# A change to a kernel

A Trainium2 kernel in raw Bass. Each change is traced through the code before it is run; then its result is given, and at the end why.

## The inputs

From the reference program:

~~~python
D_MODEL = 1024
BATCH = 1
SEQ = 1024
DEPTH = 2
N_MIXERS = 2
PLE_DIM = 256
ROPE_THETA = 10000.0
NORM_EPS = 1e-6
Q_BLOCK = 128
MLA_HEADS = 8
MLA_Q_RANK = 256
MLA_KV_RANK = 256
MLA_NOPE_DIM = 128
MLA_ROPE_DIM = 64
MLA_V_DIM = 128
MLA_WIDTH = MLA_HEADS * MLA_V_DIM
MLA_SPLITS = [MLA_Q_RANK, MLA_Q_RANK + MLA_KV_RANK, MLA_Q_RANK + MLA_KV_RANK + MLA_ROPE_DIM]
MLA_IN = MLA_Q_RANK + MLA_KV_RANK + MLA_ROPE_DIM + MLA_WIDTH
DSA_HEADS = 8
DSA_KV_HEADS = 2
DSA_HEAD_DIM = 128
DSA_WIDTH = DSA_HEADS * DSA_HEAD_DIM
IDX_HEADS = 8
IDX_DIM = 64
TOPK_MAX = 256
DSA_SIZES = [DSA_WIDTH, DSA_KV_HEADS * DSA_HEAD_DIM, DSA_KV_HEADS * DSA_HEAD_DIM,
             IDX_HEADS * IDX_DIM, IDX_DIM, IDX_HEADS, DSA_WIDTH]
DSA_SPLITS = [int(v) for v in np.cumsum(DSA_SIZES)[:-1]]
DSA_IN = int(sum(DSA_SIZES))
N_MLA_LAYERS = (DEPTH + 1) // 2
N_DSA_LAYERS = DEPTH // 2
kernel_name = "hybrid_mla_dsa_gated_ple"
_drawn_inputs = setup_inputs
def setup_inputs(seed: int = 0) -> dict:
    key = jax.random.key(seed)
    ks = jax.random.split(key, 20)
    def w(k, shape, fan_in):
        return jax.random.normal(k, shape, jnp.float32) * (fan_in ** -0.5)
    def gain(k, shape):
        return 1.0 + 0.02 * jax.random.normal(k, shape, jnp.float32)
    x = jax.random.normal(ks[0], (BATCH, SEQ, D_MODEL), jnp.float32)
    p = jax.random.normal(ks[1], (DEPTH, BATCH, SEQ, PLE_DIM), jnp.float32)
    offset = jax.random.randint(ks[2], (BATCH, 1), 0, 1024, dtype=jnp.int32)
    positions = jnp.arange(SEQ, dtype=jnp.int32)[None, :] + offset
    return {
        "x": x,
        "p": p,
        "positions": positions,
        "norm_in": gain(ks[3], (DEPTH, D_MODEL)),
        "mla_w_in": w(ks[4], (N_MLA_LAYERS, D_MODEL, MLA_IN), D_MODEL),
        "mla_q_norm": gain(ks[5], (N_MLA_LAYERS, MLA_Q_RANK)),
        "mla_kv_norm": gain(ks[6], (N_MLA_LAYERS, MLA_KV_RANK)),
        "mla_w_uq": w(ks[7], (N_MLA_LAYERS, MLA_Q_RANK, MLA_HEADS * (MLA_NOPE_DIM + MLA_ROPE_DIM)), MLA_Q_RANK),
        "mla_w_uk": w(ks[8], (N_MLA_LAYERS, MLA_KV_RANK, MLA_HEADS, MLA_NOPE_DIM), MLA_KV_RANK),
        "mla_w_uv": w(ks[9], (N_MLA_LAYERS, MLA_KV_RANK, MLA_HEADS, MLA_V_DIM), MLA_KV_RANK),
        "mla_w_out": w(ks[10], (N_MLA_LAYERS, MLA_WIDTH, D_MODEL), MLA_WIDTH),
        "dsa_w_in": w(ks[11], (N_DSA_LAYERS, D_MODEL, DSA_IN), D_MODEL),
        "dsa_w_out": w(ks[12], (N_DSA_LAYERS, DSA_WIDTH, D_MODEL), DSA_WIDTH),
        "ple_w_proj": w(ks[13], (DEPTH, PLE_DIM, D_MODEL), PLE_DIM),
        "ple_norm": gain(ks[14], (DEPTH, D_MODEL)),
        "ple_w_gate": w(ks[15], (DEPTH, D_MODEL, D_MODEL), D_MODEL),
        "final_norm": gain(ks[16], (D_MODEL,)),
    }
def setup_inputs(seed=0):
    import zlib
    import numpy as np
    out = dict(_drawn_inputs(seed))
    spreads = {}
    factors = {'norm_in': 8.0,
     'mla_q_norm': 8.0,
     'mla_kv_norm': 8.0,
     'ple_norm': 78.048,
     'final_norm': 23.399}
    for name, (base, spread) in spreads.items():
        noise = np.random.default_rng([zlib.crc32(name.encode()), seed]).standard_normal(out[name].shape)
        drawn = base * np.exp(spread * noise) if base else spread * noise
        out[name] = __import__('jax').numpy.asarray(drawn.astype(out[name].dtype))
    for name, factor in factors.items():
        out[name] = (out[name] * factor).astype(out[name].dtype)
    return out
~~~

## The kernel

This version passes the check below. Parts that the changes do not touch are left out, as marked.

~~~python
from contextlib import ExitStack
import numpy as np
import concourse.bass as bass
from concourse import mybir
ALU = mybir.AluOpType
ACT = mybir.ActivationFunctionType
F32 = mybir.dt.float32
F32R = mybir.dt.float32r
U32 = mybir.dt.uint32
I32 = mybir.dt.int32
AX_X = mybir.AxisListType.X
P = 128
S = 1024
D = 1024
T = S // P
KD = D // P
CW = 512
HEADS = 8
RANK = 256
NOPE, ROPE_D = 128, 64
MLA_SCALE = float(np.float32((NOPE + ROPE_D) ** -0.5))
HD = 128
# ... lines 23 to 26 left out
IDX_SCALE = float(IDX_DIM ** -0.5)
# ... lines 28 to 33 left out
HALF = HD // 2
# ... lines 35 to 38 left out
ACT_TILES = [5, 6, 7]
# ... lines 40 to 44 left out
RAW_SLOTS = 3
# ... lines 46 to 53 left out
FIRST_AT = {3: 0, 4: 1, 5: 2, 6: 3, 7: 4}
# ... lines 55 to 69 left out
        ("gate", "gate1", 0, CW, 0), ("gate", "gate1", CW, CW, 1)],
}
RES = ["ring0", "ring1", "headW"]
CHUNKS = [(lay, i) + c for lay in (0, 1) for i, c in enumerate(SEQ[lay])]
# ... lines 74 to 83 stand in the diff
    steps, now = [], {n: 0 for n in DMA_SEMS + PLAIN_SEMS}
    bank_free = {b: [] for b in range(8)}
    ring_at = {"A": 0, "B": 0}
    read_by = {}
    granules = [0]
    def add(kind, incs=None, ring=None, jobs=0, freed=None, wide=False, **kw):
        s = Step()
        s.kind, s.before = kind, dict(now)
        for n, k in (incs or {}).items():
            now[n] += k * (16 if n in DMA_SEMS else 1)
        s.after = dict(now)
        s.n = dict(kw)
        s.banks, s.free = [], []
        for j in range(jobs):
            if wide:
                first = (ring_at[ring] + 1) // 2 * 2 % 4
                ring_at[ring] = first + 2
                first += 4 if ring == "B" else 0
                banks = [first, first + 1]
            else:
                banks = [ring_at[ring] % 4 + (4 if ring == "B" else 0)]
                ring_at[ring] += 1
            need = {}
            for b in banks:
                for n, v in bank_free[b]:
                    need[n] = max(need.get(n, 0), v)
            s.banks.append(banks[0])
            s.free.append(sorted(need.items()))
            for b in banks:
                bank_free[b] = [(n, s.before[n] + j + 1) for n in freed]
        steps.append(s)
        return s
    def w(chunk, d, shared=False):
        lay, i, name, src, c0, n, buf = chunk
# ... lines 118 to 120 left out
        first = (lay, i) == (0, 0)
        done = "w0" if first or shared and d % 2 else "w"
        ld = "first_ld%d" % FIRST_AT[g] if g in FIRST_AT else "raw_ld%d" % (g % RAW_SLOTS)
# ... lines 124 to 151 left out
    def split4(src, slot, ready, cols=CW, **kw):
        return add("split4", {"b_full": 1, "hi": 1, "lo": 1}, ring="B", jobs=1, freed=["lo"],
                   src=src, slot=slot, ready=ready, cols=cols, **kw)
# ... lines 155 to 157 left out
        at = [c[:2] for c in CHUNKS].index((lay, i)) + 1
# ... lines 159 to 167 left out
        bank_free[s.banks[0]] = [("xadd", now["xadd"] + m + 1)]
        wo_banks[m] = s.banks[0]
    def proj(lay, i, job, freed, incs, **kw):
        c = chunk_of(lay, i)
        half = kw.pop("half", {"z": job // 4, "kpe": job, "kiwi": job}.get(c[2]))
        kw.setdefault("m", job % 4 if c[2] == "z" else 0)
        tiles = [job] if half is None else range(4 * half, 4 * half + 4)
        if "parts" not in kw:
            kw["parts"] = None
        begun = kw.get("begun")
        s = add("proj", dict(incs, a_full=1), ring=kw.pop("ring", "A"), jobs=0 if begun is not None else 1, freed=freed,
                lay=lay, chunk=i, name=c[2], cols=c[5],
                buf=c[6], job=job, half=half, w_ready=[w_after[(lay, i, d)] for d in range(KD)],
                act=max(lo_at[("act", t)] for t in tiles), **kw)
        if begun is not None:
            s.banks, s.free = [begun], [[]]
        read_by[RES[c[6]]] = ("a_full", s.after["a_full"])
        return s
# ... lines 186 to 195 left out
    def z_chunk(lay, i, base, prefetch=True, extra=None):
        for job in range(8):
# ... lines 198 to 210 left out
    def rope_job(lay, i, job, slot, extra_inc=None, **kw):
        inc = {"rot_in": 1, "rot": 1}
        inc.update(extra_inc or {})
        return proj(lay, i, job, ["rot"], inc, slot=slot, **kw)
# ... lines 215 to 222 left out
    first = chunk_of(0, 0)
# ... lines 224 to 243 left out
        group.append(c_job(t, group=group, parts=x_parts[0], tok=first_sums))
# ... lines 245 to 247 left out
    c_job(4, ring="B", group=None, parts=x_parts[1], tok=second_sums)
# ... lines 249 to 260 left out
    fk = [key_job(0, 1, job).after["fk"] for job in range(2)]
# ... lines 262 to 268 left out
        elif k in (4, 5):
# ... lines 270 to 332 left out
    z_chunk(0, 3, CW, prefetch=False, extra=z0_extra)
# ... lines 334 to 336 left out
    def s_step(lay, h, qb, q_ready, first=False, z_done=None, mask=None):
# ... lines 338 to 341 left out
        return dict(lay=lay, ps=n % 3, qb=qb, bank=s.banks[0], nb=s.after["nb"])
# ... lines 343 to 345 left out
        jobs = qb // 4 + 1
# ... lines 347 to 357 left out
    def hproj(h, names, first=0):
# ... lines 359 to 384 left out
        lo = {}
# ... lines 386 to 414 left out
        lo[7] = t_step(0, h, order[7], *pn[7])
# ... lines 416 to 430 left out
    add_at, cut_lo, sums_at, summed = {}, {0: [], 1: []}, {}, {}
    def sq_unit(n, half):
        first = sq_n.get(half, 0) == 0
        sq_n[half] = (sq_n.get(half, 0) + 1) % KD
        slot = sq_n["slot"] % 2
# ... lines 436 to 441 left out
        sums_at[half] = s.after["tok_rs"]
# ... lines 443 to 463 left out
        group, last = [], {}
# ... lines 465 to 468 left out
        for k, (j, half, m) in enumerate(WO_JOBS):
# ... lines 470 to 505 left out
        ld = add("ph_load", {"ph_ld": 1}, half=half, reader=reader).after["ph_ld"]
# ... lines 507 to 511 left out
        ld = p_half(1, ("lo", now["lo"]))
        ph = p_cut(ld)
        ld = p_half(0, ("lo", ph))
        end = {}
        for k, (j, half, m) in enumerate(GATE_JOBS):
# ... lines 517 to 548 left out
    def tail1():
        gj = 9
        ppw, last = wo_stage(1, 7, "ple1")
# ... lines 552 to 560 left out
        n, fin = 0, None
        for j in range(2):
            for i, t in enumerate(GATE_TILES):
# ... lines 564 to 582 left out
                if j == 1:
                    if i:
                        add("store_out", {"out_st": 1}, t=GATE_TILES[i - 1], fin=fin)
                    fin = add("final", {"sq": 1, "rstd": 1, "fin": 1}, t=t, ready=q.after["xadd"],
# ... lines 587 to 595 left out
    def idx_scores(t, heads):
        keys = (t + 1) * P
        for h in heads:
            add("idx", {"b_full": 1, "relu": 1, "sc": 1}, ring=next_ring(), jobs=1, freed=["relu"],
                wide=keys > CW, t=t, h=h, keys=keys, q_ready=lo_at["kiT%d" % (t // 4)], q_ld=qi_ready[t],
                x2=now["x2_st"], gfree=read_by["G"])
    fk = [key_job(1, 0, 0, parts=cut_lo[0], gz_free=now["gr"]).after["fk"]]
# ... lines 603 to 609 stand in the diff
                          x2=now["x2_st"]).after["rot"]
    def qi_split(t, ring="B"):
        ld = "qi_ld%d" % (t % 2)
        s = add("qi_split", {"b_full": 1, "hi": 1, "lo": 1, ld: 4}, ring=ring, jobs=1, freed=["lo"], slot=t % 2, rot=rot[t])
        stack_read[t] = s.after["hi"]
        qi_ready[t] = s.after[ld]
    def kv_job(t, ring="A"):
        slot = t % 2
        rope_job(1, 2, t, slot, extra_inc={"st%d" % slot: 1, "vcopy": 1}, st_before=now["st%d" % slot], ring=ring,
                 rs=sums_at[t // 4])
# ... lines 620 to 632 left out
    fk.append(key_job(1, 0, 1, parts=cut_lo[1], gz_free=now["gr"]).after["fk"])
# ... lines 634 to 637 left out
    rots.append(key_back(1, 1, fk[1], rs=sums_at[1]).after["rot"])
# ... lines 639 to 646 left out
    for t in range(FULL + 1, T):
# ... lines 648 to 651 left out
        if t + 2 < T:
            qi_job(t + 2, next_ring())
        else:
            kv_job(t - T + 3, next_ring())
# ... lines 656 to 661 stand in the diff
            first = not now["cand"]
            st = add("bit", {"cand": 1 if first else 0, "tally": len(ACT_TILES)}, bit=bits.pop(0), first=first)
            for b in (6, 7):
                bank_free[b] = bank_free[b] + [("tally", st.after["tally"])]
            return st
# ... lines 667 to 671 left out
    for t in range(KV_EARLY, T):
        for job in range(KV_EARLY) if t == KV_EARLY else ():
            ahead(next_chunk(1, 2), job)
        ahead(next_chunk(1, 2), t)
        st = search_begin()
        kv_job(t)
# ... lines 678 to 698 stand in the diff
    k_ready, v_ready, early, p0_stored = {}, {}, [], []
    def v_prep(g, ld, act_free):
        s = add("v_split", {"hi": 1, "lo": 1}, g=g, ld=ld, act_free=act_free)
# ... lines 702 to 707 stand in the diff
            kind, incs, kw = after_bits.pop(0)
            add(kind, incs, **kw)
# ... lines 710 to 720 stand in the diff
            w(chunk_of(1, 7), k // 2 - 4)
        if k == 14:
            for qb in order[:2]:
                ps = att["n"] % 3
                early.append((0, qb, e_step(s_step(1, 0, qb, max(first_q["ready"], k_ready[0]), first=True, mask=mask_made[qb])), ps))
# ... lines 726 to 733 stand in the diff
    while after_bits:
        kind, incs, kw = after_bits.pop(0)
        add(kind, incs, **kw)
    read_by["G"] = ("found", now["found"])
    act_free = now["a_full"]
    ld = first_q["next"]
# ... lines 740 to 742 left out
        hh, g, lo = ready_pv.pop(0)
# ... lines 744 to 748 left out
        lo = t_step(1, hh, qq, pn, ps)
# ... lines 750 to 753 left out
    for h in range(HEADS):
        if h and h + 1 < HEADS:
            ld = t2_load("q", h + 1, rd)
        for i, qb in enumerate(order):
            if h == 0 and i >= 2:
                for t in MASKS[0:3] if i == 2 else [MASKS[i]]:
                    mask_made[t] = add("mask", {"mk": 1}, t=t, a_full=act_free, first=t == MASKS[0]).after["mk"]
            pv = bool(ready_pv) and i % 2 == 1
            if h or i >= 2:
# ... lines 763 to 768 stand in the diff
                    transposes()
                waiting.append((h, qb, e_step(args), ps))
            if pv and i != 3:
                outputs()
# ... lines 773 to 778 left out
            if i == 6 and h == 0:
# ... lines 780 to 782 left out
                rd = ("b_full", s.after["b_full"])
            if i == 6 and h == 1:
                rd = v_prep(1, ld2, act_free)
# ... lines 786 to 802 left out
def build(nc, x_t, in_cols, p, positions, w_in0, q_norm, kv_norm, w_uq, w_uk, w_uv, w_out0, w_in1, w_out1,
# ... lines 804 to 807 left out
    with ExitStack() as ctx:
# ... lines 809 to 811 left out
        ring = [sb("ring_hi", 2 * KD * CW, F32R), sb("ring_lo", 2 * KD * CW, F32R)]
# ... lines 813 to 820 left out
        xr = sb("xr", T * D)
        raw = sb("raw", RAW_SLOTS * CW)
        p0 = sb("p0", 1024)
        p1 = sb("p1", 1024)
        cs = sb("cs", 1024)
        t2 = sb("t2", 1024)
        gz = sb("gz", 1024)
        ident = sb("ident", P)
# ... lines 829 to 835 left out
        sem = {n: ctx.enter_context(nc.semaphore(n)) for n in DMA_SEMS + PLAIN_SEMS}
        z_dram = [nc.dram_tensor("z_scratch%d" % l, [D, S], F32, kind="Internal").ap() for l in range(2)]
        x2_dram = nc.dram_tensor("x2_scratch", [D, S], F32, kind="Internal").ap()
        q_dram = nc.dram_tensor("q_scratch", [S, D], F32, kind="Internal").ap()
        kv_dram = nc.dram_tensor("kv_scratch", [S, CW], F32, kind="Internal").ap()
# ... lines 841 to 844 left out
        rs = small[:, 16:24]
        lat_ms, lat_mean, lat_rs = small[:, 96:104], small[:, 104:112], small[:, 112:120]
        one = small[:, 120:121]
# ... lines 848 to 860 left out
        def bank(b, n=CW):
            return psum[:, b * CW:b * CW + n]
# ... lines 863 to 906 left out
        def pt_at(part, buf, kt, c0, n):
            at = PT0 + buf * 2048 + kt * 256 + c0
            return act[part][:, at:at + n]
        def pt_tiles(part, buf, qb, kt, kts):
            at = PT0 + buf * 2048 + kt * 256
# ... lines 912 to 915 left out
        def kT1(part, g, c0, n):
            at = (4 + c0 // CW) * S + g * CW + c0 % CW
            return act[part][:, at:at + n]
        def v1(part, g, c0, n):
            at = (6 + c0 // CW) * S + g * CW + c0 % CW
# ... lines 921 to 926 stand in the diff
            return (kpe, head_w)[slot][part][:, c0:c0 + n]
        def mask_at(t):
            if t < T - 1:
                return ring[0][:, KD * CW + SCORE_AT[t]:KD * CW + SCORE_AT[t + 1]]
# ... lines 931 to 976 left out
        def in4(ap):
            return ap.rearrange("p (a b) -> p a b", b=P)
# ... lines 979 to 993 left out
        def _(sp):
            for s in steps:
# ... lines 996 to 1002 left out
                    sp.dma_start(t2[:, 0:RANK], q_norm.partition_broadcast(P)).then_inc(sem["lat_ld"], 16)
                    sp.dma_start(t2[:, RANK:2 * RANK], kv_norm.partition_broadcast(P)).then_inc(sem["lat_ld"], 16)
# ... lines 1005 to 1009 left out
                    sp.wait_ge(sem["lo"], s.after["lo"])
# ... lines 1011 to 1017 left out
                    sp.wait_ge(sem["lo"], s.after["lo"])
# ... lines 1019 to 1023 left out
                                         ).then_inc(sem["qi_ld%d" % n["slot"]], 16)
                elif k == "pe_load":
                    sp.wait_ge(sem["pe_st0"], n["stored"][0])
                    sp.wait_ge(sem["pe_st1"], n["stored"][1])
                    sp.wait_ge(sem["a_full"], n["reader"])
# ... lines 1029 to 1036 left out
                    ld = sem[n["ld"]] if k == "w_first" else sem["raw_ld%d" % slot]
# ... lines 1038 to 1062 left out
                    sp.wait_ge(sem[n["reader"][0]], n["reader"][1])
                    sp.dma_start(gz[:], final_norm.partition_broadcast(P)).then_inc(sem["gain"], 16)
                elif k == "tables":
                    sp.wait_ge(sem["trig"], s.after["trig"])
                    sp.dma_start(cs_dram, cs[:]).then_inc(sem["cs_st"], 16)
                elif k == "cs_load":
                    sp.wait_ge(sem["xsum"], n["read"])
                    sp.wait_ge(sem["cs_st"], 16)
                    sp.dma_start(cs[:], cs_dram).then_inc(sem["cs_ld"], 16)
                elif k == "proj" and n["name"] == "z":
                    sp.wait_ge(sem["zs"], s.after["zs"])
                    f = n["base"] + (n["job"] % 4) * P
# ... lines 1075 to 1088 stand in the diff
                    sp.wait_ge(sem["z_st1"], n["stored"][1])
                    h = n["h"]
                    sp.dma_start(gz[:], z_dram[n["lay"]][h * P:(h + 1) * P, :]).then_inc(sem["z_ld"], 16)
                elif k == "xin":
                    sp.wait_ge(sem["b_full"], n["rows_free"])
# ... lines 1094 to 1096 left out
                        sp.wait_ge(sem["x2_st"], n["x2"])
                    src = x_t if n["lay"] == 0 else x2_dram
                    sp.dma_start(p1[:, n["slot"] * CW:(n["slot"] + 1) * CW],
                                 src[n["n"] * P:(n["n"] + 1) * P, n["half"] * CW:(n["half"] + 1) * CW]
                                 ).then_inc(sem["xin%d" % n["slot"]], 16)
                elif k == "ph_load":
                    sp.wait_ge(sem[n["reader"][0]], n["reader"][1])
                    sp.dma_start(t2[:].rearrange("p (r s) -> p r s", r=2),
                                 p[0].rearrange("(r p) s -> p r s", p=P)[:, :, n["half"] * CW:(n["half"] + 1) * CW]
                                 ).then_inc(sem["ph_ld"], 16)
                elif k == "p_load":
                    sp.wait_ge(sem[n["reader"][0]], n["reader"][1])
# ... lines 1109 to 1111 left out
                                 ).then_inc(sem["p_ld%d" % n["slot"]], 16)
                elif k == "save_x":
                    sp.wait_ge(sem["xadd"], n["ready"])
                    sp.dma_start(x2_dram[n["n"] * P:(n["n"] + 1) * P, n["half"] * CW:(n["half"] + 1) * CW],
                                 x_unit(n["n"], n["half"])).then_inc(sem["x2_st"], 16)
                elif k == "t2_load":
                    sp.wait_ge(sem[n["reader"][0]], n["reader"][1])
# ... lines 1119 to 1126 stand in the diff
                elif k == "k0_load":
                    sp.wait_ge(sem["st0"], n["stored"][0])
                    sp.wait_ge(sem["st1"], n["stored"][1])
                    sp.dma_start(p1[:].rearrange("p (t c) -> p t c", c=P),
                                 kv_dram[:, 0:P].rearrange("(t p) c -> p t c", p=P)).then_inc(sem["k0_ld"], 16)
                elif k == "store_out":
                    sp.wait_ge(sem["fin"], n["fin"])
                    t = n["t"]
                    sp.dma_start(out[t * P:(t + 1) * P, :].rearrange("p (d c) -> p d c", c=P), x_tile(t)).then_inc(sem["out_st"], 16)
            sp.wait_ge(sem["out_st"], total["out_st"])
# ... lines 1137 to 1139 left out
            def linked(ins):
                chain[0] += 1
                ins.then_inc(sem["pool_chain"], 1)
                pool.wait_ge(sem["pool_chain"], chain[0])
# ... lines 1144 to 1147 left out
                    nc.gpsimd.tensor_copy(ones_r[:], kpe[0][:, 0:P].bitcast(F32)).then_inc(sem["ones"], 1)
# ... lines 1149 to 1156 left out
                    nc.gpsimd.memset(minus_half, -0.5).then_inc(sem["consts"], 1)
                    pool.wait_ge(sem["consts"], 1)
# ... lines 1159 to 1162 left out
                        pool.wait_ge(sem[n["reader"][0]], n["reader"][1])
# ... lines 1164 to 1178 left out
                    pool.wait_ge(sem["w_hi"], s.after["w_hi"])
# ... lines 1180 to 1182 left out
                    pool.wait_ge(sem["pe_st0"], n["stored"][0])
                    pool.wait_ge(sem["pe_st1"], n["stored"][1])
                    nc.gpsimd.memset(t2[:, 0:S - P], 0.0)
                    nc.gpsimd.tensor_copy(t2[:, S - P:S], tri[:]).then_inc(sem["strip"], 1)
                elif k == "mask_first":
                    t = n["t"]
                    pool.wait_ge(sem["found"], s.before["found"])
                    nc.gpsimd.tensor_scalar(mask_first(t), score_at(t), -1.0, -NEG, ALU.add, ALU.mult).then_inc(sem["mk"], 1)
                elif k == "mask":
                    t = n["t"]
                    pool.wait_ge(sem["found"], s.before["found"])
                    if n["first"]:
                        pool.wait_ge(sem["a_full"], n["a_full"])
# ... lines 1196 to 1231 left out
        def _(act_e):
# ... lines 1233 to 1235 left out
            for s in steps:
# ... lines 1237 to 1311 left out
                elif k == "key_back" and n["lay"] == 0:
                    act_e.wait_ge(sem["b_full"], s.after["b_full"])
                    nc.scalar.activation(low_keys(n["job"]), in4(bank(s.banks[0]))[:, :, ROPE_D:2 * ROPE_D],
                                         ACT.Copy).then_inc(sem["k_low"], 1)
                elif k == "pe_split":
                    stored = "pe_st%d" % (n["t"] % 2)
                    if s.before[stored]:
                        act_e.wait_ge(sem[stored], s.before[stored])
                    act_e.wait_ge(sem["b_full"], s.after["b_full"])
                    nc.scalar.activation(turned_at(n["t"])[:, 0:CW].bitcast(F32R), bank(s.banks[0]), ACT.Copy,
                                         scale=MLA_SCALE).then_inc(sem["hi"], 1)
                elif k == "bit":
                    act_e.wait_ge(sem["cand"], s.after["cand"])
                    act_e.wait_ge(sem["lo"], s.before["lo"])
                    for t in ACT_TILES:
                        i = SEARCH.index(t)
                        if s.before["tally"] or t != ACT_TILES[0]:
                            act_e.wait_ge(sem["tally"], s.before["tally"] + ACT_TILES.index(t))
                        nc.scalar.activation(bank(6, (t + 1) * P), score_at(t), ACT.Sign,
                                             bias=u_cand.bitcast(F32)[:, i:i + 1], scale=-1.0,
                                             accum_out=cnt[:, i:i + 1]).then_inc(sem["tally"], 1)
                elif k == "sel":
                    t = n["t"]
                    i = SEARCH.index(t)
                    act_e.wait_ge(sem["thr"], 1)
                    if n["side_free"]:
                        act_e.wait_ge(sem["found"], n["side_free"])
                    nc.scalar.activation(side_at(t), score_at(t), ACT.Sign, bias=u_cand.bitcast(F32)[:, i:i + 1],
                                         scale=-1.0, accum_out=cnt[:, i:i + 1]).then_inc(sem["sgn"], 1)
                elif k == "proj":
                    name, b = n["name"], s.banks[0]
                    if name == "z":
                        slot = n["slot"]
                        at = gate_rows(s)
# ... lines 1346 to 1393 left out
                elif k == "idx":
# ... lines 1395 to 1405 left out
                    nc.scalar.activation(relu_slot(k, n["keys"]), scores_in(s.banks[0], n["keys"]), ACT.Relu,
                                         scale=IDX_SCALE).then_inc(sem["relu"], 1)
                elif k == "E":
                    ps, keys = n["ps"], (n["qb"] + 1) * P
                    act_e.wait_ge(sem["nb"], n["nb"])
                    nc.scalar.activation(rows[ps][:, 0:keys], rows[ps][:, 0:keys], ACT.Exp, bias=nb[:, ps:ps + 1],
                                         scale=-1.0,
# ... lines 1413 to 1415 left out
                        kts = min(4, n["qb"] + 1 - 4 * j)
                        split_hi(s, j, pt_tiles(0, n["pbuf"], n["qb"], 4 * j, kts), in4(bank(b, kts * P)))
                elif k == "og_split":
                    d, half = n["d"], n["half"]
# ... lines 1420 to 1425 stand in the diff
                    nc.scalar.activation(v1_all(0, n["g"]), t2[:].rearrange("p (a b) -> p a b", b=CW),
                                         ACT.Copy).then_inc(sem["hi"], 1)
        @block.vector
        def _(dve):
            chain = [0]
            def linked(ins):
                chain[0] += 1
                ins.then_inc(sem["dve_chain"], 1)
                dve.wait_ge(sem["dve_chain"], chain[0])
# ... lines 1435 to 1457 left out
            for s in steps:
# ... lines 1459 to 1475 left out
                elif k == "dg":
                    dve.wait_ge(sem["dg_hi"], s.after["dg_hi"])
                    for i, t in enumerate(dg_tiles(n["half"])):
                        last = nc.vector.scalar_tensor_tensor(dg_at(1, n["half"], i), ident[:], rs[:, t:t + 1],
                                                              dg_at(0, n["half"], i).bitcast(F32), ALU.mult, ALU.subtract)
                    last.then_inc(sem["dg_lo"], 1)
                elif k == "tab":
                    dve.wait_ge(sem["cs_ld"], n["cs"])
# ... lines 1484 to 1491 stand in the diff
                    c = n["gain"] * KD + n["d"]
                    dve.wait_ge(sem["hi"], s.after["hi"])
                    nc.vector.scalar_tensor_tensor(act_at(1, n["d"], n["half"] * CW, CW), x_unit(n["d"], n["half"]),
                                                   gcol[:, c:c + 1], act_at(0, n["d"], n["half"] * CW, CW).bitcast(F32),
                                                   ALU.mult, ALU.subtract).then_inc(sem["lo"], 1)
                elif k == "sq_unit" and not n["first"]:
                    half = n["half"]
                    dve.wait_ge(sem["xsq"], s.after["xsq"])
# ... lines 1500 to 1556 left out
                elif k == "proj":
                    name, b = n["name"], s.banks[0]
                    if name == "z":
# ... lines 1560 to 1565 left out
                        if s.before["z_st%d" % slot]:
                            dve.wait_ge(sem["z_st%d" % slot], s.before["z_st%d" % slot])
                        nc.vector.tensor_tensor(gate_rows(s), bank(b), row_half(n["half"], "row") if n["lay"] else rs_row(n["half"]),
                                                ALU.mult).then_inc(sem["zr"], 1)
                    elif name == "kpe":
                        slot = n["slot"]
                        dve.wait_ge(sem["a_full"], s.after["a_full"])
# ... lines 1573 to 1579 stand in the diff
                        if name == "qi":
                            dve.wait_ge(sem["cs_ld"], n["cs"])
                            dve.wait_ge(sem["x2_st"], n["x2"])
                            if n["stack_read"]:
                                dve.wait_ge(sem["hi"], n["stack_read"])
                            rotate(s, bank(b).rearrange("p (g u e) -> p g u e", u=2, e=32), 8, 32,
# ... lines 1586 to 1594 stand in the diff
                                   trig_tile(cos_all, job, 1, g), trig_tile(sin_all, job, 1, g),
                                   [st[:, 0:g * HD].rearrange("p (g u e) -> p g u e", u=2, e=HALF)])
                    elif name == "c":
                        dve.wait_ge(sem["rstd"], s.after["rstd"])
                        dve.wait_ge(sem["lat_ld"], 32)
# ... lines 1600 to 1775 left out
                elif k == "PV":
                    h, g = n["h"], n["g"]
                    dve.wait_ge(sem["b_full"], s.after["b_full"])
                    dve.wait_ge(sem["z_ld"], n["z_ld"])
                    dst = xr[:].rearrange("p (t c) -> p t c", c=D)[:, 2 * g:2 * g + 2, h * P:(h + 1) * P]
                    nc.vector.tensor_tensor(dst, in4(bank(s.banks[0], 256)), in4(gz[:, g * 256:(g + 1) * 256]),
                                            ALU.mult).then_inc(sem["og"], 1)
# ... lines 1783 to 1788 stand in the diff
                                            v1_all(0, n["g"]).bitcast(F32), ALU.subtract).then_inc(sem["lo"], 1)
        @block.tensor
        def _(pe):
            def product(dst, lhs, rhs, start, stop):
# ... lines 1793 to 1795 left out
            def bank_free(s, j=0):
                for name, v in s.free[j]:
                    pe.wait_ge(sem[name], v)
# ... lines 1799 to 1810 left out
            for s in steps:
# ... lines 1812 to 1843 left out
                elif k == "split4":
                    pe.wait_ge(sem[n["ready"][0]], n["ready"][1])
                    bank_free(s)
                    if n["src"] == "xr":
                        src = xr[:, n["t"] * D:n["t"] * D + CW]
                    else:
                        src = (t2 if n["src"] == "t2" else p1)[:, n["j"] * CW:(n["j"] + 1) * CW]
                    for i in range(4):
# ... lines 1852 to 1857 stand in the diff
                    for i in range(4):
                        last = nc.tensor.transpose(bank(s.banks[0])[:, i * P:(i + 1) * P],
                                                   qi_stack(n["slot"])[:, i * P:(i + 1) * P], ident[:])
                    last.then_inc(sem["b_full"], 1)
                elif k == "key_back":
                    pe.wait_ge(sem["fk"], n["fk"])
                    bank_free(s)
                    src = gz[:, n["job"] * CW:(n["job"] + 1) * CW] if n["lay"] else key_rows(n["job"])
# ... lines 1866 to 2062 left out
~~~

## The check

Each version is built for the chip and then run in the instruction-level simulator with its race detector on. The run must end, and the outputs must be finite and agree with the reference within bounds. A version can fail by a data race, a semaphore race, a deadlock, NaN or inf, wrong values, a read of memory that it has not written, or a refusal by the build. The simulator fills memory that was never written with NaN and refuses most reads of bytes that still belong to an earlier tile. The race detector takes semaphore waits and drains, with what follows from them, as order. Queue order serves between TensorE's matmuls and transposes, except in the row-tile case below; on another engine it does not order a compute instruction's write after an earlier compute instruction's read, whatever the distance. It also counts as data races, when nothing orders them, two engines on one PSUM bank and 32-partition quadrant, reads included; two matmuls from different row tiles of one tiling mode into one bank and quadrant; and two Pool instructions in which different Q7 cores both read or both write the same 16 partitions, the cores being counted from each operand's start partition. A wait on an engine's compute instruction covers its earlier compute instructions. Most reads of SBUF or PSUM bytes last written under another tensor's name are refused, padding included.

## Change 1, to the kernel above

~~~diff
--- before.py
+++ after.py
@@ -74,10 +74,10 @@
 DMA_SEMS = (["raw_ld%d" % i for i in range(RAW_SLOTS)] + ["first_ld%d" % i for i in FIRST_AT.values()] +
             ["x_ld%d" % i for i in range(2 * KD)] +
             ["const_ld", "gain", "z_st0", "z_st1", "z_ld", "xin0", "xin1", "p_ld0", "p_ld1",
-             "x2_st", "ph_ld", "st0", "st1", "cs_st", "cs_ld", "t2_ld", "k0_ld", "lat_ld", "pe_st0", "pe_st1", "pe_ld0", "pe_ld1", "qi_ld0", "qi_ld1", "out_st"])
+             "x2_st", "ph_ld", "st0", "st1", "cs_st", "cs_ld", "t2_ld", "k0_ld", "lat_ld", "pe_st0", "pe_st1", "pe_ld0", "pe_ld1", "q_swap0", "q_swap1", "tab_ld", "qi_ld0", "qi_ld1", "out_st"])
 PLAIN_SEMS = ["a_full", "b_full", "hi", "lo", "sq", "rstd", "xn", "w", "zs", "rot_in", "rot",
               "xadd", "sg", "pp", "relu", "sc", "nb", "ex", "pn", "og", "stage", "trig",
-              "consts", "ones", "strip", "xsq", "xacc", "tok_ms", "tok_rs", "dg_hi", "dg_lo", "rb", "zr", "gr", "xt", "xsum", "mk", "vcopy", "found", "thr", "sgn", "widx", "w_hi", "w0", "fk", "tally", "cand", "pool_chain", "dve_chain", "fin", "k_low"]
+              "consts", "ones", "strip", "xsq", "xacc", "tok_ms", "tok_rs", "dg_hi", "dg_lo", "rb", "zr", "gr", "xt", "xsum", "qp", "tt", "scaled", "mk", "vcopy", "found", "thr", "sgn", "widx", "w_hi", "w0", "fk", "tally", "cand", "pool_chain", "dve_chain", "fin", "k_low"]
 class Step:
     pass
 def plan():
@@ -603,7 +603,7 @@
     x_cut(1, range(KD), "in1", gate_end[1])
     cs = add("cs_load", {"cs_ld": 1}, read=now["xsum"])
     def scale_tables(half):
-        add("tab", None, half=half, cs=cs.after["cs_ld"], rs=sums_at[half])
+        add("tab", {"scaled": 1}, half=half, cs=cs.after["cs_ld"], rs=sums_at[half])
     rot, qi_ready, stack_read = {}, {}, {}
     def qi_job(t, ring="A"):
         rot[t] = rope_job(1, 1, t, t % 2, cs=cs.after["cs_ld"], stack_read=stack_read.get(t - 2), ring=ring,
@@ -656,6 +656,8 @@
         idx_scores(t, range(4, IDX_HEADS))
         add("idx_mask", None, t=t)
     read_by["G"] = ("sc", now["sc"])
+    idx_read = ("b_full", now["b_full"])
+    add("tab_turn", {"b_full": 2, "tt": 2, "tab_ld": 3}, ring="B", jobs=2, freed=["tt"], scaled=now["scaled"], sc=now["sc"])
     bits = [31 - i for i in range(32)]
     def search_begin():
         if bits:
@@ -678,21 +680,30 @@
         search_end(st)
         if t == 5:
             search()
+    q_pending = []
+    def q_job(i, job):
+        slot = job % 2
+        proj(1, i, job, ["qp"], {"qp": 1, "q_swap%d" % slot: 2}, slot=slot, half=job // 4, m=job % 4,
+             st_before=now["st%d" % slot], added=now["rot"])
+        q_pending.append(dict(slot=slot, head=4 * (i - 3) + job % 4, half=job // 4, qp=now["qp"], swapped=now["q_swap%d" % slot]))
+    def q_add():
+        kw = q_pending.pop(0)
+        add("q_add", {"rot": 1, "st%d" % kw["slot"]: 1}, **kw)
     for i in (3, 4):
         for t in range(T):
             ahead(next_chunk(1, i), t)
             slot = t % 2
             st = search_begin()
-            rope_job(1, i, t, slot, extra_inc={"st%d" % slot: 1}, base=(i - 3) * CW, st_before=now["st%d" % slot])
+            q_job(i, t)
+            if len(q_pending) > 1:
+                q_add()
             search_end(st)
-    q_stored = (now["st0"], now["st1"])
     def t2_load(what, i, reader):
-        return add("t2_load", {"t2_ld": 1}, what=what, i=i, reader=reader, stored=q_stored).after["t2_ld"]
+        return add("t2_load", {"t2_ld": 1}, what=what, i=i, reader=reader, stored=first_q["stored"]).after["t2_ld"]
     def q_prep(h, ld):
-        s = None
-        for j in range(2):
-            s = split4("t2", 0, ("t2_ld", ld), dest="qT", slot2=h % 2, j=j)
-        return s.after["lo"], ("b_full", s.after["b_full"])
+        s = add("q_split", {"hi": 1, "lo": 1}, slot=h % 2, ld=ld, free=q_read[h - 2] if h > 1 else idx_read)
+        return s.after["lo"], ("lo", s.after["lo"])
+    q_read = {}
     first_q = {}
     after_bits = [("last_step", {"thr": 1}, {})]
     after_bits += [("sel", {"found": 1, "sgn": 1}, {"t": t, "side_free": max(0, j - 1)}) for j, t in enumerate(SELECT)]
@@ -702,6 +713,11 @@
         v_ready[g] = s.after["lo"]
         return ("lo", s.after["lo"])
     def z_extra(k):
+        if k == 0:
+            q_add()
+            first_q["stored"] = (now["st0"], now["st1"])
+            first_q["ld"] = t2_load("q", 0, t2_free)
+            first_q["k0"] = add("k0_load", {"k0_ld": 1}, stored=first_q["stored"]).after["k0_ld"]
         if k in TWO_ROUNDS:
             search()
         if not bits and 8 <= k < 14 and after_bits:
@@ -710,11 +726,11 @@
             if kw.get("t") in order[:2]:
                 mask_made[kw["t"]] = add("mask_first", {"mk": 1}, t=kw["t"]).after["mk"]
         if k == 10:
-            first_q["ready"], rd = q_prep(0, ld)
+            first_q["ready"], rd = q_prep(0, first_q["ld"])
             first_q["v_ld"] = t2_load("v", 0, rd)
         if k == 12:
             for j in range(2):
-                k_ready[0] = split4("p1", 0, ("k0_ld", k0.after["k0_ld"]), dest="kT", g=0, j=j).after["lo"]
+                k_ready[0] = split4("p1", 0, ("k0_ld", first_q["k0"]), dest="kT", g=0, j=j).after["lo"]
         if k == 13:
             first_q["next"] = t2_load("q", 1, v_prep(0, first_q["v_ld"], now["a_full"]))
         if k in (9, 11, 13):
@@ -726,8 +742,7 @@
             kind, incs, kw = after_bits.pop(0)
             add(kind, incs, **kw)
             p0_stored.extend(gate_free[j] for j in range(2))
-    ld = t2_load("q", 0, ("b_full", now["b_full"]))
-    k0 = add("k0_load", {"k0_ld": 1}, stored=q_stored)
+    t2_free = ("b_full", now["b_full"])
     add("silu_room", {}, rot=now["rot"])
     z_chunk(1, 5, 0, extra=z_extra)
     z_chunk(1, 6, CW, prefetch=False, extra=z_extra)
@@ -763,6 +778,7 @@
                 ps = att["n"] % 3
                 args = s_step(1, h, qb, max(q_at[h], k_ready[h // GROUP]), z_done=p0_stored if h == 0 and i == 2 else None,
                               mask=mask_made[qb])
+                q_read[h] = ("a_full", now["a_full"])
                 if i == 3 and pv:
                     outputs()
                 if len(waiting) > 1:
@@ -921,6 +937,12 @@
             return act[part][:, at:at + n]
         def v1_all(part, g):
             return act[part][:, 6 * S:8 * S].rearrange("p (a b) -> p a b", b=S)[:, :, g * CW:(g + 1) * CW]
+        cosT, sinT = xr[:, 36 * P:44 * P], xr[:, 44 * P:52 * P]
+        turned_tab = xr[:, 52 * P:60 * P]
+        def q_side(slot):
+            return turned_tab[:, slot * CW:(slot + 1) * CW]
+        def q_swapped(slot):
+            return p0[:, slot * CW:(slot + 1) * CW]
         def mask_first(t):
             return xr[:, 36 * P:36 * P + 7 * P] if t == 6 else xr[:, 43 * P:51 * P]
         def qT1(part, slot, c0, n):
@@ -1075,14 +1097,28 @@
                     half = n["job"] // 4
                     sp.dma_start(z_dram[n["lay"]][f:f + P, half * CW:(half + 1) * CW],
                                  gate_rows(s)).then_inc(sem["z_st%d" % n["slot"]], 16)
-                elif k == "proj" and n["name"] in ("q", "kv"):
+                elif k == "proj" and n["name"] == "kv":
                     sp.wait_ge(sem["rot"], s.after["rot"])
-                    if n["name"] == "kv":
-                        sp.wait_ge(sem["vcopy"], s.after["vcopy"])
+                    sp.wait_ge(sem["vcopy"], s.after["vcopy"])
                     t = n["job"]
-                    dst = (kv_dram[t * P:(t + 1) * P, :] if n["name"] == "kv"
-                           else q_dram[t * P:(t + 1) * P, n["base"]:n["base"] + CW])
-                    sp.dma_start(dst, p1[:, n["slot"] * CW:(n["slot"] + 1) * CW]).then_inc(sem["st%d" % n["slot"]], 16)
+                    sp.dma_start(kv_dram[t * P:(t + 1) * P, :], p1[:, n["slot"] * CW:(n["slot"] + 1) * CW]
+                                 ).then_inc(sem["st%d" % n["slot"]], 16)
+                elif k == "proj" and n["name"] == "q":
+                    sp.wait_ge(sem["qp"], s.after["qp"])
+                    sp.wait_ge(sem["rot"], n["added"])
+                    for a, b in ((0, HALF), (HALF, 0)):
+                        sp.dma_start(q_swapped(n["slot"])[a:a + HALF], q_side(n["slot"])[b:b + HALF]
+                                     ).then_inc(sem["q_swap%d" % n["slot"]], 16)
+                elif k == "q_add":
+                    sp.wait_ge(sem["rot"], s.after["rot"])
+                    sp.dma_start(q_dram[n["head"] * P:(n["head"] + 1) * P, n["half"] * CW:(n["half"] + 1) * CW],
+                                 p1[:, n["slot"] * CW:(n["slot"] + 1) * CW]).then_inc(sem["st%d" % n["slot"]], 16)
+                elif k == "tab_turn":
+                    sp.wait_ge(sem["tt"], s.after["tt"])
+                    sp.wait_ge(sem["sc"], n["sc"])
+                    for dst, src in ((cosT[0:HALF], turned_tab[0:HALF]), (cosT[HALF:P], turned_tab[0:HALF]),
+                                     (sinT[0:HALF], turned_tab[HALF:P])):
+                        sp.dma_start(dst, src).then_inc(sem["tab_ld"], 16)
                 elif k == "z_load":
                     sp.wait_ge(sem[n["reader"][0]], n["reader"][1])
                     sp.wait_ge(sem["z_st0"], n["stored"][0])
@@ -1119,8 +1155,10 @@
                     sp.wait_ge(sem["st0"], n["stored"][0])
                     sp.wait_ge(sem["st1"], n["stored"][1])
                     i = n["i"]
-                    src = {"q": q_dram[:, i * P:(i + 1) * P] if n["what"] == "q" else None,
-                           "k": kv_dram[:, (i % 2) * P:(i % 2) * P + P],
+                    if n["what"] == "q":
+                        sp.dma_start(t2[:], q_dram[i * P:(i + 1) * P, :]).then_inc(sem["t2_ld"], 16)
+                        continue
+                    src = {"k": kv_dram[:, (i % 2) * P:(i % 2) * P + P],
                            "v": kv_dram[:, 256 + (i % 2) * P:256 + (i % 2) * P + P]}[n["what"]]
                     sp.dma_start(t2[:].rearrange("p (t c) -> p t c", c=P),
                                  src.rearrange("(t p) c -> p t c", p=P)).then_inc(sem["t2_ld"], 16)
@@ -1420,6 +1458,17 @@
                     act_e.wait_ge(sem["og"], s.after["og"])
                     act_e.wait_ge(sem["b_full"], n["act_free"])
                     nc.scalar.activation(in4(act_at(0, d, half * CW, CW)), og_at(d, half), ACT.Copy).then_inc(sem["hi"], 1)
+                elif k == "tab_turn":
+                    for j in range(2):
+                        act_e.wait_ge(sem["b_full"], s.before["b_full"] + j + 1)
+                        if j == 0:
+                            act_e.wait_ge(sem["sc"], n["sc"])
+                        nc.scalar.activation(sinT[HALF:P, j * CW:(j + 1) * CW], bank(s.banks[j])[HALF:P], ACT.Copy, scale=-1.0)
+                        nc.scalar.activation(turned_tab[:, j * CW:(j + 1) * CW], bank(s.banks[j]), ACT.Copy).then_inc(sem["tt"], 1)
+                elif k == "q_split":
+                    act_e.wait_ge(sem["t2_ld"], n["ld"])
+                    act_e.wait_ge(sem[n["free"][0]], n["free"][1])
+                    nc.scalar.activation(qT1(0, n["slot"], 0, S), t2[:], ACT.Copy).then_inc(sem["hi"], 1)
                 elif k == "v_split":
                     act_e.wait_ge(sem["t2_ld"], n["ld"])
                     act_e.wait_ge(sem["a_full"], n["act_free"])
@@ -1484,8 +1533,9 @@
                     dve.wait_ge(sem["tok_rs"], n["rs"])
                     t = 4 * n["half"]
                     factor = rs[:, t:t + 4].unsqueeze(2).to_broadcast([P, 4, HALF])
-                    linked(nc.vector.tensor_tensor(sin_all[:, t:t + 4], sin_all[:, t:t + 4], factor, ALU.mult))
-                    linked(nc.vector.tensor_tensor(cos_all[:, t:t + 4], cos_all[:, t:t + 4], factor, ALU.mult))
+                    nc.vector.tensor_tensor(sin_all[:, t:t + 4], sin_all[:, t:t + 4], factor, ALU.mult)
+                    nc.vector.tensor_tensor(cos_all[:, t:t + 4], cos_all[:, t:t + 4], factor, ALU.mult).then_inc(sem["scaled"], 1)
+                    dve.wait_ge(sem["scaled"], s.after["scaled"])
                 elif k == "silu_room":
                     dve.wait_ge(sem["rot"], n["rot"])
                 elif k == "x_cut":
@@ -1573,7 +1623,16 @@
                         dve.wait_ge(sem["rb"], 2)
                         nc.vector.tensor_tensor(key_rows(slot), bank(b), rs_row(n["half"]),
                                                 ALU.mult).then_inc(sem["fk"], 1)
-                    elif name in ("qi", "kv", "q"):
+                    elif name == "q":
+                        slot, c = n["slot"], n["half"] * CW
+                        dve.wait_ge(sem["a_full"], s.after["a_full"])
+                        dve.wait_ge(sem["tt"], 2)
+                        dve.wait_ge(sem["tab_ld"], 48)
+                        if n["st_before"]:
+                            dve.wait_ge(sem["st%d" % slot], n["st_before"])
+                        nc.vector.tensor_tensor(p1[:, slot * CW:(slot + 1) * CW], bank(b), cosT[:, c:c + CW], ALU.mult)
+                        nc.vector.tensor_tensor(q_side(slot), bank(b), sinT[:, c:c + CW], ALU.mult).then_inc(sem["qp"], 1)
+                    elif name in ("qi", "kv"):
                         dve.wait_ge(sem["a_full"], s.after["a_full"])
                         slot, job = n["slot"], n["job"]
                         st = p1[:, slot * CW:(slot + 1) * CW]
@@ -1586,9 +1645,8 @@
                                    trig_tile(cos_all, job, 2, 8), trig_tile(sin_all, job, 2, 8),
                                    [qi_stack(job).rearrange("p (g u e) -> p g u e", u=2, e=32)])
                         else:
-                            g = 4 if name == "q" else 2
-                            if name == "kv":
-                                dve.wait_ge(sem["vcopy"], s.after["vcopy"])
+                            g = 2
+                            dve.wait_ge(sem["vcopy"], s.after["vcopy"])
                             if n["st_before"]:
                                 dve.wait_ge(sem["st%d" % slot], n["st_before"])
                             rotate(s, bank(b, g * HD).rearrange("p (g u e) -> p g u e", u=2, e=HALF), g, HALF,
@@ -1783,6 +1841,15 @@
                 elif k == "og_split":
                     d, half = n["d"], n["half"]
                     split_lo(s, 0, in4(act_at(1, d, half * CW, CW)), og_at(d, half), in4(act_at(0, d, half * CW, CW)))
+                elif k == "q_add":
+                    at = p1[:, n["slot"] * CW:(n["slot"] + 1) * CW]
+                    dve.wait_ge(sem["qp"], n["qp"])
+                    dve.wait_ge(sem["q_swap%d" % n["slot"]], n["swapped"])
+                    nc.vector.tensor_tensor(at, at, q_swapped(n["slot"]), ALU.add).then_inc(sem["rot"], 1)
+                elif k == "q_split":
+                    dve.wait_ge(sem["hi"], s.after["hi"])
+                    nc.vector.tensor_tensor(qT1(1, n["slot"], 0, S), t2[:], qT1(0, n["slot"], 0, S).bitcast(F32),
+                                            ALU.subtract).then_inc(sem["lo"], 1)
                 elif k == "v_split":
                     dve.wait_ge(sem["hi"], s.after["hi"])
                     nc.vector.tensor_tensor(v1_all(1, n["g"]), t2[:].rearrange("p (a b) -> p a b", b=CW),
@@ -1852,6 +1919,15 @@
                         last = nc.tensor.transpose(bank(s.banks[0])[:, i * P:(i + 1) * P], src[:, i * P:(i + 1) * P],
                                                    ident[:])
                     last.then_inc(sem["b_full"], 1)
+                elif k == "tab_turn":
+                    pe.wait_ge(sem["scaled"], n["scaled"])
+                    for j in range(2):
+                        bank_free(s, j)
+                        for i in range(4):
+                            t = 4 * j + i
+                            last = nc.tensor.transpose(bank(s.banks[j])[:, i * P:(i + 1) * P],
+                                                       cs[:].rearrange("p (u t e) -> p u t e", u=2, e=HALF)[:, :, t, :], ident[:])
+                        last.then_inc(sem["b_full"], 1)
                 elif k == "qi_split":
                     pe.wait_ge(sem["rot"], n["rot"])
                     bank_free(s)
~~~

### Trace

1. The diff, in order.
- Semaphores: q_swap0, q_swap1 and tab_ld (DMA); qp, tt and scaled (plain).
- `tab` gains `scaled`. Its two in-place DVE multiplies on cs lose their chain links.
- `tab_turn`: two ring-B banks, transposing cs into xr columns 36P to 60P.
- `q_job`/`q_add` replace `rope_job` for q. They use p1, p0 and xr 52P:60P, and q_dram becomes head-major.
- `t2_load`, `q_prep` and `k0_load` are reordered. The last `q_add` and the first loads move to `z_extra(0)`. `q_split` replaces `split4` for q, and `q_read` is new.
- The remaining hunks are the matching SP, ACT, DVE and PE branches.

2. `tab`. Is cs ordered without the links? Sin and cos are disjoint halves. Cos carries `.then_inc(sem["scaled"], 1)` and DVE then waits `s.after["scaled"]`. A wait on an engine's compute instruction covers its earlier compute instructions, so sin is included. Two calls give scaled = 2, and PE waits `n["scaled"]`, taken after both. Closed.

3. `tab_turn` arithmetic. The view `"p (u t e) -> p u t e"` at tile t gives 128 columns (2 x 64). Transposed, partitions 0..63 hold u=0 and 64..127 hold u=1, with tokens along columns. PE gives one b_full per bank; ACT waits before+1, then before+2. tt ends at 2. SP waits tt = 2 and then makes three copies, so tab_ld = 48. The result is cosT = [cos; cos] and sinT = [sin; -sin], if u=0 is cosine. The definition of cos_all is left out, but all three copies assume the same order. ACT reads PSUM and writes SBUF on the same partitions 64..127; the immediate scale is legal.

4. Is the sign right? For features x1 (0..63) and x2 (64..127), q_side = [x1 sin; -x2 sin]. The copies `((0, HALF), (HALF, 0))` make q_swapped = [-x2 sin; x1 sin]. Added to [x1 cos; x2 cos], this is the rotation. The token factor rs lies in the scaled table, along columns, as the feature-major output needs. Head 4*(i-3)+job%4 and half job//4 cover 8 heads by 2 halves. The `q_dram` rows are 1024 by 1024, so the shapes fit. `proj` keeps the given m and half. Its PE lines are left out.

5. Who held xr 36P:60P before? ACT and SP both wait `n["sc"]`, the end of the relu consumers. The maps of scores and relu slots are left out. Summing tiles 1 to 8 gives 36P of scores, consistent with a free area from 36P. Scratch of the search is not printed. Afterwards `mask_first` writes 36P:51P. It waits on found, whose steps follow every q multiply in the plan; the DVE lines that raise found are left out.

6. The q pipeline, first trips.
- Job 0 (slot 0): DVE waits a_full, tt 2, tab_ld 48 and st0, writes p1[0:512] and q_side(0), qp = 1. SP waits qp 1 and the earlier rot, then sends two swaps, q_swap0 = 32.
- Job 1 (slot 1): qp = 2. Then `q_add` for job 0: DVE waits qp 1 and q_swap0 32, adds in place and raises rot. SP stores.
- Job 2 (slot 0): st_before includes job 0's store; `added` includes job 0's rot. So p1 is free and q_swapped(0) has been read.
Is q_side(0) rewritten during the job 0 swap? DVE passed q_swap0 32 in `q_add` 0 first. Closed.

7. Middle and last. At job 9, `q_add` 8 follows with q_swap0 at 160 (five jobs by 32), every increment complete before the next swap is issued. After job 15, one entry stays pending and `z_extra(0)` pops it. The `stored` pair is then taken, after this store, so `t2_load` and `k0_load` see all sixteen. The k0 write into p1 waits both stores. Closed. Bank release: freed `qp` is raised by the second of DVE's two reads, so both are covered.

8. p0. Layer-1 z gate rows appear to use p0, since `p0_stored` gathers gate_free. `silu_room` waits `now["rot"]`, but the last `q_add` now comes later, in `z_extra(0)`, and reads p0[512:1024]. Does a DVE gate write to slot 1 follow unordered? DVE queue order does not settle it. gate_rows, the place where z_chunk calls `extra` and the DVE search steps are left out. Search rounds with `linked` operations would wait past that read. The question stays open, with no printed failure.

9. Banks of `tab_turn`. Ring B may give 4,5 or 6,7. The `bit` step later writes banks 6 and 7 from ACT, while ACT's copies read the `tab_turn` banks. Its waits are cand and lo, not tt, so 6,7 would leave an ACT write after an ACT read. The last two wide ring-B idx jobs, if rings alternate, start at f and f+2. From f=0, ring_at becomes 4 and the banks are 4,5; from f=2 they are 6,7. next_ring and lines 620 to 651 are left out, so the parity is not fixed. This is possible, not shown.

10. `q_split`. ACT waits t2_ld, then idx_read or q_read[h-2], and raises hi. DVE waits hi, reads t2 and raises lo. The next t2 load waits lo, which covers ACT's read too. For h = 0 the operand slot was last read by idx on PE, and idx_read is its b_full. For h = 1 the load follows v_prep, whose act_free is the a_full of k = 13. For h = 2, q_read[0] is set after every head-0 `s_step`. The DVE write of the low part inherits ACT's wait through hi. Closed, provided `s_step` raises a_full; that line is left out.

11. Deadlock? SP order is swap 0, swap 1, store 0, swap 2. DVE order is q 0, q 1, add 0, q 2. Each waits only on earlier work. At k = 0 SP stores 15, then loads q and k0; the b_full there was taken before the z chunk. Closed. DMA operands are SBUF or DRAM only, never PSUM, as the Trainium skill's "PSUM — Partial Sum Buffer" page requires.

12. Weighing. The values, the swap pipeline and the load chain close. Two same-engine reuses remain open: the last p0 read before a gate write, and banks 6/7 before the first bit step. Either would be a data race, but both rest on unprinted lines. The riskiest new access is the swap into p0, closed for repeat jobs by `sp.wait_ge(sem["rot"], n["added"])`. The forecast is a pass, with a data race as the main alternative.

Verdict before the run: it passes the check (chance of passing: 63 in 100).

### Result

The version was refused by the build.

~~~text
AssertionError: matmul: the stationary operand (lhsT) lowers to [[1024, 128], [512, 2], [1, 64]], which must be a [K, M] pattern with exactly one free dimension (got 3 dims including the partition dim); slice or rearrange lhsT so its free dims merge (the compiler back end: "RHS AP can only have one free dimension")
  line 2132, in kernel: build(nc, h["x_t"], h["in_cols"], h["p"].rearrange("l b s c -> (l b) s c"), h["positions"],
  line 1857, in build: @block.tensor
  line 1928, in _: last = nc.tensor.transpose(bank(s.banks[j])[:, i * P:(i + 1) * P],
~~~

## Trying a fix

The build stops at the `tab_turn` transpose. The message gives lhsT as [[1024, 128], [512, 2], [1, 64]]: 128 partitions of the 1024-column `cs`, then 2 halves 512 columns apart, then 64 adjacent columns. Tile t of the view `[:, :, t, :]` starts at 64t and jumps 512 after 64 columns, so its two free dimensions cannot merge. The stationary operand may have only one. Step 3 counted 128 columns but did not test the pattern. One repair gives PE 128 adjacent columns in the order u, then e. `cosT` is free after `n["sc"]` and is filled only after `tt`, so DVE can first reorder the scaled table there, token tile by token tile. This keeps full transposes and the later layout; two half transposes would instead write PSUM from partition 64. The other printed transposes take adjacent slices.

~~~diff
--- before.py
+++ after.py
@@ -658,5 +658,5 @@
     read_by["G"] = ("sc", now["sc"])
     idx_read = ("b_full", now["b_full"])
-    add("tab_turn", {"b_full": 2, "tt": 2, "tab_ld": 3}, ring="B", jobs=2, freed=["tt"], scaled=now["scaled"], sc=now["sc"])
+    add("tab_turn", {"scaled": 1, "b_full": 2, "tt": 2, "tab_ld": 3}, ring="B", jobs=2, freed=["tt"], sc=now["sc"])
     bits = [31 - i for i in range(32)]
     def search_begin():
@@ -1847,4 +1847,8 @@
                     dve.wait_ge(sem["q_swap%d" % n["slot"]], n["swapped"])
                     nc.vector.tensor_tensor(at, at, q_swapped(n["slot"]), ALU.add).then_inc(sem["rot"], 1)
+                elif k == "tab_turn":
+                    dve.wait_ge(sem["sc"], n["sc"])
+                    nc.vector.tensor_copy(cosT.rearrange("p (t u e) -> p u t e", u=2, e=HALF),
+                                          cs[:].rearrange("p (u t e) -> p u t e", u=2, e=HALF)).then_inc(sem["scaled"], 1)
                 elif k == "q_split":
                     dve.wait_ge(sem["hi"], s.after["hi"])
@@ -1921,5 +1925,5 @@
                     last.then_inc(sem["b_full"], 1)
                 elif k == "tab_turn":
-                    pe.wait_ge(sem["scaled"], n["scaled"])
+                    pe.wait_ge(sem["scaled"], s.after["scaled"])
                     for j in range(2):
                         bank_free(s, j)
@@ -1927,5 +1931,5 @@
                             t = 4 * j + i
                             last = nc.tensor.transpose(bank(s.banks[j])[:, i * P:(i + 1) * P],
-                                                       cs[:].rearrange("p (u t e) -> p u t e", u=2, e=HALF)[:, :, t, :], ident[:])
+                                                       cosT[:, t * P:(t + 1) * P], ident[:])
                         last.then_inc(sem["b_full"], 1)
                 elif k == "qi_split":
~~~

Each lhsT is now 128 adjacent columns. DVE raises `scaled` to 3 after the copy and PE waits for 3. The SP copies into `cosT` wait `tt` = 2, which follows both `b_full` increments and so the PE reads. New risk is the earlier DVE write to xr 36P:44P, guarded by `sc`. Two older doubts weigh more: banks 6 and 7 before the first `bit`, and the last p0 read before a gate write. Either could now surface as a race. Chance of passing: 55 in 100.

The patched version failed with a data race.

~~~text
RaceCondition: Single-core race (core 0)
WRITE(psum) without proper synchronization with prior op READ(psum) which is Activation instruction #502, but this WRITE is only synchronized with Activation instructions through #500.
Prior Instruction I-3556 : ACT Activation out=[dt.float32@xr_set+6656:[[8192, 128], [1, 512]]] in=[dt.float32@psum_set+3072:[[4096, 128], [1, 512]], 0, 1, 0] func=ActivationFunctionType.Copy  update:S[tt]++1
Current Instruction I-3562 : ACT Activation wait:S[lo]>=237 out=[dt.float32@psum_set+3072:[[4096, 128], [1, 768]], dt.float32@small_set+67:[[128, 128], [1, 1]]] in=[dt.float32@xr_set+1920:[[8192, 128], [1, 768]], dt.float32@bits_u_set+15:[[36, 128], [1, 1]], -1, 0] func=ActivationFunctionType.Sign  update:S[tally]++1
~~~

### A second try, on top of the first

The first fault is gone: the version builds and runs, and the race of step 9 shows. The prior op I-3556 is ACT's first `turned_tab` copy: it reads psum_set+3072, which is bank 6 (6 times 512), and writes xr_set+6656, column 52P. The current op I-3562 is the `Sign` activation of the first `bit`, writing 768 columns from bank 6. It waits `lo` 237, and the detector finds it ordered only through ACT #500, while the read is #502. `tab_turn` set this off: `bit` takes banks 6 and 7 without `bank_free`, and neither `cand` nor `lo` implies `tt`. ACT must therefore wait for `tt` after its copies, which covers both banks for every later write. The same slip is likely in step 8: the last `q_add` reads p0 after the `silu_room` wait, before DVE gate rows. A second `silu_room` after it supplies that wait.

~~~diff
--- before.py
+++ after.py
@@ -716,4 +716,5 @@
         if k == 0:
             q_add()
+            add("silu_room", {}, rot=now["rot"])
             first_q["stored"] = (now["st0"], now["st1"])
             first_q["ld"] = t2_load("q", 0, t2_free)
@@ -1466,4 +1467,5 @@
                         nc.scalar.activation(sinT[HALF:P, j * CW:(j + 1) * CW], bank(s.banks[j])[HALF:P], ACT.Copy, scale=-1.0)
                         nc.scalar.activation(turned_tab[:, j * CW:(j + 1) * CW], bank(s.banks[j]), ACT.Copy).then_inc(sem["tt"], 1)
+                    act_e.wait_ge(sem["tt"], s.after["tt"])
                 elif k == "q_split":
                     act_e.wait_ge(sem["t2_ld"], n["ld"])
~~~

ACT passes `tt` = 2 only when all four of its bank reads have ended, so the `Sign` writes to banks 6 and 7 are ordered. The wait is for increments that ACT has already queued, so it cannot deadlock; the same holds for DVE and `rot`. The remaining risk is in left-out lines: where `z_chunk` calls `extra`, other writers of p0, and scratch in xr that overlaps the tables. Nothing after the first `bit` has yet been checked. Chance of passing: 66 in 100.

The patched version passed the check.

The run confirms that the two patches together build and pass the check; the patched version was not run on a chip. The ACT wait cures the race for the check. The second `silu_room` rests on left-out lines, as its try's "likely" says, so its need is not proven. With the first patch PE's transposes also wait for `sc`, through the DVE copy. The ACT wait could instead stand in the `bit` branch.

## Why change 1 failed

The rule of the first fault comes from the build's message: a stationary operand has one free dimension. No printed line of the kernel before the change gave `cs` to TensorE.

The second rule comes from the check's description: outside TensorE, queue order does not order a compute instruction's write after an earlier compute instruction's read, whatever the distance. Here ACT, whose `Sign` writes over columns of a bank it has read, needs a wait or an explicit drain that covers that read. Before the change the nearest reads of those banks were likely the relu reads of `idx`, covered through `relu` by the DVE work before `cand`.

On a chip. The build refuses this version, so no program exists and nothing reaches a chip.

The trace in hindsight. Step 3 went wrong. It counted features and partitions, but the strides of the view were never written down. Legality was checked for the ACT operands and, in step 11, for DMA memory, but not for this TensorE operand.

Step 9 found the second fault and named the missing wait. It could not fix the parity from the printed lines; the first try's run did, with the first of the two banks at 6. Step 12 then weighed it as an open question and forecast a pass. Step 8's p0 question stays unsettled: the run that raced stopped at the banks, and the patched version added a wait for p0 before it could show whether one was needed.

To carry over. When a new transpose or matmul takes a rearranged slice as its stationary operand, write out its steps and counts and confirm that the free dimensions merge into one; a total of 128 columns is not enough. When a new step reads PSUM banks that a later step takes without the usual release waits, find the wait that covers the read, even on the same engine.
